# A change to a kernel

A Trainium2 kernel in Tile. Each change is traced through the code before it is run; then its result is given, and at the end why.

## The inputs

From the reference program:

~~~python
D_MODEL = 1024
BATCH = 1
SEQ = 1024
DEPTH = 2
DEC_BATCH = 8
DEC_SEQ = 1
PAST_LEN = 4096
PAGE_SIZE = 128
N_META = 16
N_A_LAYERS = DEPTH // 2
N_B_LAYERS = DEPTH - N_A_LAYERS
NORM_EPS = 1e-6
GDN_HEADS = 8
GDN_DK = 128
GDN_DV = 128
GDN_CONV = 4
GDN_CHUNK = 64
GDN_KEY = GDN_HEADS * GDN_DK
GDN_VAL = GDN_HEADS * GDN_DV
GDN_QKV = 2 * GDN_KEY + GDN_VAL
GDN_IN = GDN_QKV + GDN_VAL + 2 * GDN_HEADS
MLA_HEADS = 8
MLA_Q_LORA = 384
MLA_KV_LORA = 256
MLA_NOPE = 128
MLA_ROPE = 64
MLA_V = 128
MLA_SCALE = 1.0 / math.sqrt(MLA_NOPE + MLA_ROPE)
ROPE_THETA = 10000.0
Q_BLOCK = 128
D_FF = 2816
FFN_CONV = 3
kernel_name = 'yoco_gdn_mla_convffn_step'
~~~

The reference program's inputs, by name, type and shape:

~~~text
x_prompt: float32 [1, 1024, 1024]
x_sample: float32 [8, 1, 1024]
state_delta_S: float32 [1, 8, 8, 128, 128]
state_delta_conv: float32 [1, 8, 3, 3072]
state_ffn_conv: float32 [2, 8, 2, 5632]
cache_kv_latent: float32 [320, 128, 256]
cache_k_rope: float32 [320, 128, 64]
page_table: int32 [8, 32]
meta_tokens: float32 [16, 1024]
a_norm_pre: float32 [1, 1024]
a_norm_post: float32 [1, 1024]
a_w_in: float32 [1, 1024, 4112]
a_conv_w: float32 [1, 4, 3072]
a_log: float32 [1, 8]
a_dt_bias: float32 [1, 8]
a_out_norm: float32 [1, 128]
a_w_out: float32 [1, 1024, 1024]
kv_norm: float32 [1024]
kv_w_a: float32 [1024, 320]
kv_a_norm: float32 [256]
kv_w_uk: float32 [256, 8, 128]
kv_w_uv: float32 [256, 8, 128]
b_norm_pre: float32 [1, 1024]
b_norm_post: float32 [1, 1024]
b_w_q_a: float32 [1, 1024, 384]
b_q_a_norm: float32 [1, 384]
b_w_q_b: float32 [1, 384, 1536]
b_w_out: float32 [1, 1024, 1024]
f_norm_pre: float32 [2, 1024]
f_norm_post: float32 [2, 1024]
f_w_up: float32 [2, 1024, 5632]
f_conv_w: float32 [2, 3, 5632]
f_conv_b: float32 [2, 5632]
f_w_down: float32 [2, 2816, 1024]
~~~

## The kernel

This version passes the check below. Parts that the changes do not touch are left out, as marked.

~~~python
import heapq
import math
from contextlib import ExitStack
import numpy as np
import concourse.bass as bass
import concourse.tile as tile
from concourse import mybir
from concourse._compat import with_exitstack
F32 = mybir.dt.float32
F32R = mybir.dt.float32r
I32 = mybir.dt.int32
AF = mybir.ActivationFunctionType
ALU = mybir.AluOpType
AX = mybir.AxisListType
PSUM = bass.MemoryType.PSUM
DRAM = bass.MemoryType.DRAM
P = 128
D = 1024
KT = D // P
NS = 8
NM = 16
SEQ = 1024
NP = NM + SEQ
T = NS + NP
CH = [(0, 280), (280, 384), (664, 384)]
# ... lines 26 to 28 left out
H = 8
QKV = 3072
C = 116
NCK = 9
PADT = C * NCK
FF = 2816
NFT = FF // P
# ... lines 36 to 48 left out
def tile_step(ctx: ExitStack, tc: tile.TileContext, I, O, stop=None):
    nc = tc.nc
    V, A, G, PE, SP = nc.vector, nc.scalar, nc.gpsimd, nc.tensor, nc.sync
# ... lines 52 to 55 left out
    cp = ctx.enter_context(tc.tile_pool(name="const", bufs=1))
    xs_ = {}
    def open_x(nm, order=(0, 2, 1)):
        es = ExitStack()
        xp = es.enter_context(tc.tile_pool(name=nm, bufs=1, side="right", reuse_waits="tile"))
        xs_["es"] = es
        hl = {}
        for c in order:
            for x in "hl":
                hl[x, c] = xp.tile([P, KT, CH[c][1]], F32R, name=f"{nm}{x}{c}")
        return [hl["h", c] for c in range(3)], [hl["l", c] for c in range(3)]
    def open_acc():
        es = ExitStack()
        xp = es.enter_context(tc.tile_pool(name="acc", bufs=1, side="right", reuse_waits="tile"))
        xs_["acc"] = es
        return [xp.tile([P, KT, n], F32, name=f"acc{c}") for c, (_, n) in enumerate(CH)]
    dp = ctx.enter_context(tc.tile_pool(name="scratch", bufs=1, space=DRAM))
    wg = ctx.enter_context(tc.tile_pool(name="w", bufs=2, side="right"))
    ug = ctx.enter_context(tc.tile_pool(name="u", bufs=3, side="right"))
    mg = ctx.enter_context(tc.tile_pool(name="mm", bufs=2, space=PSUM))
    def utile(nm):
        return ug.tile([P, 388], F32, tag="u", name=nm)
    def mtile(nm):
        return mg.tile([P, 512], F32, tag="mm", name=nm)
    epst = cp.tile([P, 1], F32, name="epst")
    G.memset(epst, EPS)
    def rsqrt(dst, src, scale, n=P):
        A.activation(dst, src, AF.Ln, bias=epst[:n], scale=scale)
        A.activation(dst, dst, AF.Exp, scale=-0.5)
    ident = cp.tile([P, P], F32, name="ident")
    SP.dma_start(ident, I["c_ident"])
    ones = cp.tile([P, P], F32, name="ones")
    G.memset(ones, 1.0)
    xh, xl = open_x("xa", ORD)
    x_d = dp.tile([P, KT, T], F32, name="x_d")
    RS = cp.tile([P, T], F32, name="RS")
    vec = cp.tile([P, 80], F32, name="vec")
    vcol = {}
    fcv = cp.tile([P, 2, 4, 2 * NFT], F32, name="fcv")
    acv = cp.tile([P, 96], F32, name="acv")
    def load_tokens(xt, bi):
        if bi == 0:
            SP.dma_start(xt[0:NS, :], I["x_sample"].rearrange("b o d -> (b o) d"))
            SP.dma_start(xt[NS:NS + NM, :], I["meta_tokens"])
        else:
            SP.dma_start(xt, I["x_prompt"][0, 128 * (bi - 1):128 * bi, :])
    def act_set():
        tc.keep_in_program_order(A.preload_act_table_set("natural_log_exp_and_others"))
    def silu(*ts):
        for t in ts:
# ... lines 106 to 143 stand in the diff
            rsqrt(ss[:n], ss[:n], 1.0 / D, n)
            V.tensor_scalar(xt[:n], xt[:n], ss[:n], None, op0=ALU.mult)
# ... lines 146 to 152 stand in the diff
                V.tensor_tensor(xl[c][:, 4 * hf:4 * hf + 4, o:o + n], px[:, :, :n],
                                xh[c][:, 4 * hf:4 * hf + 4, o:o + n], op=ALU.subtract)
    def vc(nm, k=0):
        return vec[:, vcol[nm] + k:vcol[nm] + k + 1]
    def wsplit(pool, st, kt, m, fold, tag, out=None):
        if fold is not None:
            fo = vec[:, vcol[fold]:vcol[fold] + kt]
            G.tensor_tensor(st, st, bc(fo, [P, kt, m]), op=ALU.mult)
        if out is None:
            hi = pool.tile([P, KT * P], F32R, tag=tag + "h", name="wh")
            lo = pool.tile([P, KT * P], F32R, tag=tag + "l", name="wl")
        else:
            hi, lo = out(), out()
        hi, lo = (t[:, :kt * m].rearrange("p (k m) -> p k m", k=kt) for t in (hi, lo))
        A.copy(hi, st)
        V.tensor_tensor(lo, st, hi, op=ALU.subtract)
        return hi, lo
    def wprep(pool, src, kt, m, fold=None, tag="w", out=None):
        st = pool.tile([P, KT * P], F32, tag=tag + "s", name="ws", bufs=1)[:, :kt * m].rearrange("p (k m) -> p k m", k=kt)
        SP.dma_start(st, src)
        return wsplit(pool, st, kt, m, fold, tag, out)
    def mm3(ps, wh, wl, ah, al, start, stop):
        PE.matmul(ps, wh, ah, start=start, stop=False)
        PE.matmul(ps, wh, al, start=False, stop=False)
        PE.matmul(ps, wl, ah, start=False, stop=stop)
    def proj(ps, wh, wl, c):
        for k in range(KT):
            mm3(ps, wh[:, k, :], wl[:, k, :], xh[c][:, k, :], xl[c][:, k, :], k == 0, k == KT - 1)
    def stat(pp, aps, n, dst, dim):
        sm = utile("st_sum")
        for k, a in enumerate(aps):
            sq = utile("st_sq") if k else sm
            A.activation(sq[:, :n], a, AF.Square)
            if k:
                V.tensor_tensor(sm[:, :n], sm[:, :n], sq[:, :n], op=ALU.add)
        ps = pp("st_ps")
        PE.matmul(ps[:, :n], ones, sm[:, :n], start=True, stop=True)
        rsqrt(dst, ps[:, :n], 1.0 / dim)
    def boundary(pp, wide, c, wname, split=True, halves=False, store=False):
        t0, n = CH[c]
# ... lines 193 to 195 left out
        def add_sq(sm, k):
            sq = wide("sq") if k else sm
            A.activation(pair(sq), a_[:, k:k + 2, :], AF.Square)
            if k:
                V.tensor_tensor(sm[:, :2 * n], sm[:, :2 * n], sq[:, :2 * n], op=ALU.add)
        def finish(sm, out):
# ... lines 202 to 205 left out
            rsqrt(out, ps[:, :n], 1.0 / D)
        def residual(k):
            ts = wide("xr")
            ts = [(pair(ts[0]), slice(k, k + 2))] if len(ts) == 1 else [(t[:, :n], k + j) for j, t in enumerate(ts)]
            for t, ks in ts:
                if halves:
                    G.tensor_tensor(t, xh[c][:, ks, :], xl[c][:, ks, :], op=ALU.add)
# ... lines 213 to 215 left out
        r = utile("st_r")
        sm = wide("s0")
        for k in range(0, KT, 2):
            add_sq(sm, k)
        finish(sm, r[:, :n])
        for k in range(0, KT, 2):
            res = residual(k)
            V.tensor_tensor(a_[:, k:k + 2, :], a_[:, k:k + 2, :], r[:, :n].unsqueeze(1).to_broadcast([P, 2, n]), op=ALU.mult)
            for j in range(2):
                V.scalar_tensor_tensor(a_[:, k + j, :], a_[:, k + j, :], vc(wname, k + j), res[j],
                                       op0=ALU.mult, op1=ALU.add)
# ... lines 227 to 229 left out
        for k in range(0, KT, 2):
            A.copy(xh[c][:, k:k + 2, :], a_[:, k:k + 2, :])
            add_sq(sm, k)
            G.tensor_tensor(xl[c][:, k:k + 2, :], a_[:, k:k + 2, :], xh[c][:, k:k + 2, :], op=ALU.subtract)
# ... lines 234 to 236 left out
    def outp(w, src_d, groups, pool, p0, p1, first=False, skip=0, ob=4):
        def span(c):
            t0, n = CH[c]
            return (t0, n, 0) if c else (t0 + skip, n - skip, skip)
        def prep(g):
            return [wprep(wg, w[P * h:P * h + P, :].rearrange("p (k m) -> p k m", m=P), KT, P, out=out) for h, out in g]
        yield p0
        nxt = None
        tot, q0 = sum(len(g) for g in groups), p0
        for gi, g in enumerate(groups):
            ws = nxt or prep(g)
            dq = (p1 - p0) * len(g) / tot
            for ci, c in enumerate(ORD):
                t0, n, s = span(c)
                yield q0 + dq * ci / 3.0
                hl = []
                for h, _ in g:
                    t = utile("of")
                    SP.dma_start(t[:, :n], src_d[h][:, t0:t0 + n])
                    oh, ol = (pool.tile([P, 384], F32R, tag="og" + x, name="og" + x, bufs=ob)[:, :n] for x in "hl")
                    A.copy(oh, t[:, :n])
                    V.tensor_tensor(ol, t[:, :n], oh, op=ALU.subtract)
                    hl.append((oh, ol))
                for m in range(KT):
                    yield q0 + dq * (8 * ci + m) / 24.0
                    ps = mtile("psop")
                    for i in range(len(g)):
                        mm3(ps[:, :n], ws[i][0][:, m, :], ws[i][1][:, m, :], hl[i][0], hl[i][1], i == 0, i == len(g) - 1)
                    a = acc[c][:, m, s:]
                    if first and gi == 0:
                        A.copy(a, ps[:, :n])
                    else:
                        V.tensor_tensor(a, a, ps[:, :n], op=ALU.add)
                    if ci == 1 and m == 0 and gi + 1 < len(groups):
                        nxt = prep(groups[gi + 1])
            q0 += dq
    def dump(nm):
        with tc.tile_pool(name="dump", bufs=1) as pool:
            for c, (t0, n) in enumerate(CH):
                tt = pool.tile([P, KT, 384], F32, name="dumpt")
                V.tensor_tensor(tt[:, :, :n], xh[c], xl[c], op=ALU.add)
                SP.dma_start(O[nm][:, :, t0:t0 + n], tt[:, :, :n])
    og_d = [dp.tile([P, T], F32, name=f"og_d{h}") for h in range(H)]
    gcd = dp.tile([NCK * H, C], F32, name="gcd")
    egd = dp.tile([NS, H], F32, name="egd")
    ud = [dp.tile([4 * NCK, 32, 32], F32, name=f"ud{i}") for i in range(2)]
    xd = [dp.tile([4 * NCK, 32, 32], F32, name=f"xd{i}") for i in range(2)]
    LC = 32 + NP
# ... lines 285 to 294 stand in the diff
    bt = gp.tile([C, NCK, H], F32, name="bt")
    nbt = gp.tile([C, NCK, H], F32, name="nbt")
    gc = gp.tile([C, NCK, H], F32, name="gc")
    egc = gp.tile([C, NCK, H], F32, name="egc")
    etl = gp.tile([C, NCK, H], F32, name="etl")
    eg8 = gp.tile([NS, H], F32, name="eg8")
    neg8 = gp.tile([NS, H], F32, name="neg8")
    be8 = gp.tile([NS, H], F32, name="be8")
    egB = gp.tile([P, NS, H], F32, name="egB")
    X = gp.tile([C, NCK, C], F32, name="X")
    Tt = gp.tile([P, NCK, 64], F32, name="Tt")
    kqz = gp.tile([P, NS * 64], F32, name="kqz")
# ... lines 307 to 338 stand in the diff
            A.activation(tmp, tmp, AF.Exp)
# ... lines 340 to 359 stand in the diff
        A.activation(eg8, eg8, AF.Exp)
        V.tensor_scalar(neg8, eg8, -1.0, None, op0=ALU.mult)
        SP.dma_start(egd, eg8)
        SP.dma_start(egB, egd.rearrange("s h -> (s h)").partition_broadcast(P))
        ps1 = psA.tile([P, NCK, H], F32, tag="g", name="psgc")
        PE.matmul(ps1[:C], triu, gt, start=True, stop=True)
        V.tensor_copy(gc, ps1[:C])
        ps1 = psS.tile([P, NCK, H], F32, tag="s", name="psgl")
        PE.matmul(ps1[:C], ones[:C, :C], gt, start=True, stop=True)
        V.tensor_tensor(etl, ps1[:C], gc, op=ALU.subtract)
        A.activation(etl, etl, AF.Exp)
        A.activation(egc, gc, AF.Exp)
        A.activation(bt, ps[:C, :, 8:16], AF.Sigmoid)
        A.activation(be8, ps8[:NS, 8:16], AF.Sigmoid)
        act_set()
# ... lines 375 to 386 stand in the diff
        tiles += [(h, 0), (h, 1), (h, 2)] + ([(h - 1, 3)] if h else [])
    tiles.append((H - 1, 3))
    prepped = {}
    def prep(n):
        if n < len(tiles) and n not in prepped:
# ... lines 392 to 445 stand in the diff
        return t[:, 32 + C * k:32 + C * k + C]
    def sum_sq(dst, ps, g):
        sq = rp.tile([C, P], F32, tag="sq", name="sq")
        for i in range(3):
            A.activation(sq, ps[:C, i, :], AF.Square, accum_out=dst[:, 3 * g + i:3 * g + i + 1])
    def chunks(h, p0, p1):
        pos = lambda f: p0 + (p1 - p0) * f
        yield pos(0.0)
        hd = heads[h]
        qt, kt, vt = hd["q"], hd["k"], hd["v"]
        ps = psA.tile([P, 3, P], F32, tag="g", name="pscs")
        for ti in range(3):
            PE.transpose(ps[:11, ti, :], hd["cs"][:, ti, :], ident)
        csT = rp.tile([11, 3, P], F32, tag="qkv8", name="csT")
        A.copy(csT, ps[:11])
        SP.dma_start(O["s_delta_conv"][0, :, 2, :].rearrange("s (t c) -> s t c", t=3)[:, :, P * h:P * h + P], csT[0:8])
        SP.dma_start(O["p_delta_conv"][0, 0].rearrange("s (t c) -> s t c", t=3)[:, :, P * h:P * h + P], csT[8:11])
        ps = psA.tile([P, 3, P], F32, tag="g", name="psq8")
        for i, t in enumerate((qt, kt, vt)):
            PE.transpose(ps[:NS, i, :], t[:, 0:29:4], ident)
        qkv8 = hd["qkv8"] = rp.tile([NS, 3, P], F32, tag="qkv8", name="qkv8")
        A.copy(qkv8, ps[:NS])
        E = hd["E"] = hp.tile([C, NCK, C], F32, tag="E", name="E", bufs=2)
        KG = hp.tile([C, NCK, P], F32, tag="KG", name="KG")
        KL = hd["KL"] = hp.tile([C, NCK, P], F32, tag="KL", name="KL", bufs=2)
        U = hp.tile([C, NCK, C], F32, tag="U", name="U")
        ssk = rp.tile([C, NCK], F32, tag="ssk", name="ssk")
        ssq = rp.tile([C, NCK], F32, tag="ssq", name="ssq")
        egl = hd["egl"] = rp.tile([P, NCK], F32, tag="egl", name="egl")
        GCs = []
        for g in range(3):
            gs = slice(3 * g, 3 * g + 3)
            yield pos(0.02 + 0.10 * g)
            GC = rp.tile([P, 3, C], F32, tag="GC", name="GC", bufs=3)
            GCs.append(GC)
            SP.dma_start(GC, gcd.rearrange("(k h) c -> h k c", h=H)[h, gs, :].partition_broadcast(P))
            for i in range(3):
                k = 3 * g + i
                V.tensor_scalar(E[:, k, :], GC[:C, i, :], gc[:, k, h:h + 1], 0.0, op0=ALU.subtract, op1=ALU.min)
            A.activation(E[:, gs, :], E[:, gs, :], AF.Exp)
            G.tensor_tensor(E[:, gs, :], E[:, gs, :], triu.unsqueeze(1).to_broadcast([C, 3, C]), op=ALU.mult)
            A.activation(GC, GC, AF.Exp)
            G.tensor_copy(egl[:, gs], GC[:, :, C - 1])
            ps = psA.tile([P, 3, P], F32, tag="g", name="pstr")
            for i in range(3):
                PE.transpose(ps[:C, i, :], ck(kt, 3 * g + i), ident)
            sum_sq(ssk, ps, g)
            rk = rp.tile([C, 3], F32, tag="rk", name="rk")
            rsqrt(rk, ssk[:, gs], 1.0, C)
            Kh = rp.tile([C, 3, P], F32, tag="Kh", name="Kh")
            V.tensor_tensor(Kh, ps[:C], bc(rk, [C, 3, P]), op=ALU.mult)
            yield pos(0.05 + 0.10 * g)
            ps = psA.tile([P, 3, C], F32, tag="g", name="pskt")
            for i in range(3):
                PE.transpose(ps[:, i, :], Kh[:, i, :], ident[:C, :C])
            A.copy(kt[:, 32 + 3 * C * g:32 + 3 * C * (g + 1)], ps.rearrange("p a b -> p (a b)"))
            yield pos(0.08 + 0.10 * g)
            ps = psA.tile([P, 3, C], F32, tag="g", name="pskk")
            for i in range(3):
                PE.matmul(ps[:C, i, :], ck(kt, 3 * g + i), ck(kt, 3 * g + i), start=True, stop=True)
            for i in range(3):
                k = 3 * g + i
                V.scalar_tensor_tensor(U[:, k, :], ps[:C, i, :], bt[:, k, h:h + 1], E[:, k, :], op0=ALU.mult, op1=ALU.mult)
            G.tensor_tensor(KG[:, gs, :], Kh, bc(egc[:, gs, h], [C, 3, P]), op=ALU.mult)
            G.tensor_tensor(KL[:, gs, :], Kh, bc(etl[:, gs, h], [C, 3, P]), op=ALU.mult)
        yield pos(0.32)
        uds, xds = ud[h % 2], xd[h % 2]
        u4 = uds.rearrange("(b k) i j -> b i k j", b=4)
        for b, (b0, b1) in enumerate(BB):
            SP.dma_start(u4[b, :b1 - b0, :, :b1 - b0], U[b0:b1, :, b0:b1])
        ins = hp.tile([3 * NI, 32, 32], F32, tag="ins", name="ins")
        for q in range(3):
            SP.dma_start(ins[NI * q:NI * q + NI], uds)
        xs = rp.tile([3 * NI, 11, 32], F32, tag="xs", name="xs", bufs=1)
        SP.dma_start(xs, I["c_eye3"])
        for g in range(3):
            gs = slice(3 * g, 3 * g + 3)
            yield pos(0.33 + 0.04 * g)
            ps = psA.tile([P, 3, P], F32, tag="g", name="pstq")
            for i in range(3):
                PE.transpose(ps[:C, i, :], ck(qt, 3 * g + i), ident)
            sum_sq(ssq, ps, g)
            ps = psA.tile([P, 3, C], F32, tag="g", name="psqk")
            for i in range(3):
                PE.matmul(ps[:C, i, :], ck(kt, 3 * g + i), ck(qt, 3 * g + i), start=True, stop=True)
            V.tensor_tensor(E[:, gs, :], ps[:C], E[:, gs, :], op=ALU.mult)
            q3 = qt[:, 32 + 3 * C * g:32 + 3 * C * (g + 1)]
            G.tensor_tensor(q3, q3, GCs[g].rearrange("p a b -> p (a b)"), op=ALU.mult)
        frq = hd["frq"] = rp.tile([C, NCK], F32, tag="frq", name="frq")
        frq2 = hd["frq2"] = rp.tile([C, NCK], F32, tag="frq2", name="frq2")
        rsqrt(frq, ssq, 1.0, C)
        V.tensor_scalar(frq, frq, DKS, None, op0=ALU.mult)
        V.tensor_tensor(frq2, frq, frq, op=ALU.mult)
        Vt = hd["Vt"] = hp.tile([C, NCK, P], F32, tag="Vt", name="Vt")
        for g in range(3):
            ps = psA.tile([P, 3, P], F32, tag="g", name="psv")
            for i in range(3):
                PE.transpose(ps[:C, i, :], ck(vt, 3 * g + i), ident)
            A.copy(Vt[:, 3 * g:3 * g + 3, :], ps[:C])
        for j in range(31):
            yield pos(0.46 + 0.14 * j / 31)
            m, nr = 31 - j, j // 3 + 1
            tm = rp.tile([3 * NI, 176], F32, tag="tm", name="tm")
            t3 = tm[:, :nr * m].rearrange("p (k i) -> p k i", i=m)
# ... lines 550 to 612 left out
    def recur(h, p0, p1):
        pos = lambda f: p0 + (p1 - p0) * f
        yield pos(0.0)
        hd = heads[h]
        qt, E, uB, KL, wT = hd["q"], hd["E"], hd["Vt"], hd["KL"], hd["wT"]
        frq, frq2, egl, qkv8 = hd["frq"], hd["frq2"], hd["egl"], hd["qkv8"]
        S = None
        Ss = hp.tile([P, NS, P], F32, tag="Ss", name="Ss")
        SP.dma_start(Ss, I["state_delta_S"][0, :, h].rearrange("s k v -> k s v"))
        for g in range(3):
            gs = slice(3 * g, 3 * g + 3)
            pso = psB.tile([P, 3, P], F32, tag="o", name="pso")
            for i in range(3):
                yield pos(0.7 * (3 * g + i) / 9)
# ... lines 627 to 629 left out
                else:
                    p1_ = psS.tile([P, P], F32, tag="s", name="p1")
                    PE.matmul(p1_[:C, :], wT[:, k, :], S, start=True, stop=True)
                    PE.matmul(pso[:C, i, :], ck(qt, k), S, start=True, stop=False)
                    vn = rp.tile([C, P], F32, tag="vn", name="vn")
                    V.scalar_tensor_tensor(vn, p1_[:C, :], nbt[:, k, h:h + 1], uB[:, k, :], op0=ALU.mult, op1=ALU.add)
                p2 = psS.tile([P, P], F32, tag="s", name="p2")
                PE.matmul(p2, KL[:, k, :], vn, start=True, stop=True)
                PE.matmul(pso[:C, i, :], E[:, k, :], vn, start=(S is None), stop=True)
                Sn = rp.tile([P, P], F32, tag="S", name="S")
                if S is None:
                    A.copy(Sn, p2)
                else:
                    V.scalar_tensor_tensor(Sn, S, egl[:, k:k + 1], p2, op0=ALU.mult, op1=ALU.add)
                S = Sn
            f = rp.tile([C, 3], F32, tag="f", name="f")
            sq = rp.tile([C, P], F32, tag="sq", name="sqo")
# ... lines 647 to 651 left out
            on = rp.tile([C, 3, P], F32, tag="on", name="on", bufs=1)
            V.tensor_tensor(on, pso[:C], bc(f, [C, 3, P]), op=ALU.mult)
            ps = psB.tile([P, 3 * C], F32, tag="o", name="psot")
            for i in range(3):
                PE.transpose(ps[:, C * i:C * i + C], on[:, i, :], ident[:C, :C])
            n = 3 * C if g < 2 else NP - 6 * C
            o0 = NS + 3 * C * g
            og = rp.tile([P, 3 * P], F32, tag="on", name="og", bufs=1)
            V.scalar_tensor_tensor(og[:, :n], ps[:, :n], vc("a_out"), hd["z"][:, o0:o0 + n], op0=ALU.mult, op1=ALU.mult)
            SP.dma_start(og_d[h][:, o0:o0 + n], og[:, :n])
        SP.dma_start(O["p_delta_S"][0, 0, h], S)
        yield pos(0.72)
        sq = rp.tile([NS, 2, P], F32, tag="sq8", name="sq8", bufs=1)
        s2 = rp.tile([NS, 2], F32, tag="s28", name="s28")
# ... lines 666 to 670 left out
        yield pos(0.75)
        ps = psB.tile([P, 2, NS], F32, tag="o", name="ps8t")
        for i in range(2):
            PE.transpose(ps[:, i, :], qkv8[:, i, :], ident[:NS, :NS])
        V.tensor_copy(kqz[:, 0:65 * 7 + 1:65], ps[:, 1, :])
        V.tensor_copy(kqz[:, 32:32 + 65 * 7 + 1:65], ps[:, 0, :])
        yield pos(0.78)
        p8 = psS.tile([P, P], F32, tag="s", name="p8")
        for s in range(NS):
            PE.matmul(p8[:64, :], kqz[:, 64 * s:64 * s + 64], Ss[:, s, :], start=(s == 0), stop=(s == NS - 1))
        vn = rp.tile([NS, P], F32, tag="vn", name="vn8")
        V.scalar_tensor_tensor(vn, p8[0:NS, :], neg8[:, h:h + 1], qkv8[:, 2, :], op0=ALU.mult, op1=ALU.add)
# ... lines 683 to 685 left out
        vr = hp.tile([P, NS, P], F32, tag="ins", name="vr")
        SP.dma_start(vr, vd.rearrange("s v -> (s v)").partition_broadcast(P).rearrange("p (s v) -> p s v", s=NS))
        o8 = rp.tile([NS, P], F32, tag="vn", name="o8")
        A.activation(o8, p8[32:32 + NS, :], AF.Copy)
        V.tensor_scalar(o8, o8, eg8[:, h:h + 1], None, op0=ALU.mult)
        qk = rp.tile([NS, 1], F32, tag="qk8", name="qk8")
        V.tensor_tensor(sq[:, 0, :], qkv8[:, 0, :], qkv8[:, 1, :], op=ALU.mult)
        V.tensor_reduce(qk, sq[:, 0, :], axis=AX.X, op=ALU.add)
        V.scalar_tensor_tensor(o8, vn, qk, o8, op0=ALU.mult, op1=ALU.add)
        A.activation(sq[:, 0, :], o8, AF.Square, accum_out=qk)
        rsqrt(qk, qk, 1.0 / P, NS)
        V.tensor_scalar(o8, o8, qk, None, op0=ALU.mult)
        yield pos(0.85)
        ps = psB.tile([P, NS], F32, tag="o", name="pso8")
        PE.transpose(ps, o8, ident[:NS, :NS])
        og8 = rp.tile([P, NS], F32, tag="og8", name="og8")
        V.scalar_tensor_tensor(og8, ps, vc("a_out"), hd["z"][:, 0:NS], op0=ALU.mult, op1=ALU.mult)
        SP.dma_start(og_d[h][:, 0:NS], og8)
        for s in range(NS):
            if s % 2 == 0:
                yield pos(0.9 + 0.01 * s)
            V.tensor_scalar(vr[:, s, :], vr[:, s, :], kqz[:, 65 * s:65 * s + 1], None, op0=ALU.mult)
            V.scalar_tensor_tensor(Ss[:, s, :], Ss[:, s, :], egB[:, s, h:h + 1], vr[:, s, :], op0=ALU.mult, op1=ALU.add)
        SP.dma_start(O["s_delta_S"][0, :, h].rearrange("s k v -> k s v"), Ss)
    def merge(*streams):
        q = []
        for i, g in enumerate(streams):
            q.append((next(g), i, g))
        heapq.heapify(q)
        while q:
            _, i, g = heapq.heappop(q)
            try:
                heapq.heappush(q, (next(g), i, g))
            except StopIteration:
# ... lines 720 to 726 stand in the diff
        merge(*streams)
    def tail_a():
        nonlocal acc, ogp
        yield 0.3
        xs_["es"].close()
        acc = open_acc()
        ogp = esr.enter_context(tc.tile_pool(name="ogt", bufs=4, side="right", reuse_waits="tile"))
        yield from outp(w, og_d, (((0, None), (1, None)), ((2, wxt), (3, wxt))), ogp, 0.3, 1.0, True)
    def wxt():
        return ogp.tile([P, D], F32R, tag="wx", name="wx", bufs=4)
    def tail_b():
        for bi, (t0, n) in enumerate(BLK):
            yield 0.05 + 0.4 * bi / 9
            xt = zp.tile([P, T], F32, tag="z", name="xt", bufs=2)[:, :D]
            load_tokens(xt, bi)
            for k0 in range(0, KT, 3):
                q = min(3, KT - k0)
                px = psA.tile([P, 3, P], F32, tag="g", name="pxr")
                for k in range(q):
                    PE.transpose(px[:, k, :n], xt[:n, (k0 + k) * P:(k0 + k + 1) * P], ident[:n, :n])
                xo = utile("xo")[:, :3 * P].rearrange("p (a b) -> p a b", a=3)
                A.copy(xo[:, :q, :n], px[:, :q, :n])
                SP.dma_start(x_d[:, k0:k0 + q, t0:t0 + n], xo[:, :q, :n])
    acc = ogp = None
    esr = ExitStack()
    w = I["a_w_out"][0]
    merge(inproj(len(tiles) - 1, len(tiles), 0, 0.3), chunks(H - 1, 0, 1), recur(H - 2, 0, 1), tail_a())
    merge(recur(H - 1, 0, 1), tail_b(), outp(w, og_d, (((4, None), (5, None)),), ogp, 0.1, 1.0))
    if stop == "og":
        esr.close()
        xs_["acc"].close()
        es.close()
        for h in range(H):
            SP.dma_start(O["dbg"][h], og_d[h])
# ... lines 761 to 763 left out
    es.close()
    xh, xl = open_x("xf")
    def boundaries(wname):
        with ExitStack() as es:
            bp = es.enter_context(tc.tile_pool(name="bnd", bufs=1, reuse_waits="tile"))
            xp = es.enter_context(tc.tile_pool(name="bxr", bufs=2, reuse_waits="tile"))
            stp = es.enter_context(tc.tile_pool(name="bst", bufs=2, space=PSUM, reuse_waits="tile"))
            def wide(nm):
                if nm == "xr":
                    return [xp.tile([P, 768], F32, tag=nm, name=nm)]
                return bp.tile([P, 768], F32, tag=nm, name=nm, bufs=1 if nm[1].isdigit() else 2)
            for c in ORD:
                boundary(lambda nm: stp.tile([P, 512], F32, tag="st", name=nm), wide, c, wname, store=(c == 0))
    boundaries("a_post")
    if stop == "xa":
        dump("dbg")
        xs_["es"].close()
        xs_["acc"].close()
        return
    def ffn(l, last):
        GR = 2
        NG = NFT // GR
        with ExitStack() as es:
            def pool(nm, bufs, **kw):
                return es.enter_context(tc.tile_pool(name=nm, bufs=bufs, reuse_waits="tile", **kw))
            gp = pool("fg", 2 * GR)
# ... lines 790 to 793 left out
            dnp = pool("fdn", 4, space=PSUM)
            stp = pool("fst", 2, space=PSUM)
            LW = 24 + NP
            stT = fp.tile([P, 2 * NFT, 16], F32, name="fstT")
            for g in range(0, 2 * NFT, 8):
                q = min(8, 2 * NFT - g)
                srow = fup.tile([16, 8 * P], F32, tag=f"y{g // 8 % 2}", name="fsrow", bufs=1)
                SP.dma_start(srow[:, :P * q], I["state_ffn_conv"][l, :, :, P * g:P * (g + q)].rearrange("s r c -> (s r) c"))
                ps = stp.tile([P, 512], F32, tag="tr", name="fpst")
                for j in range(q):
                    PE.transpose(ps[:, 16 * j:16 * j + 16], srow[:, P * j:P * j + P], ident[:16, :16])
                V.tensor_copy(stT[:, g:g + q, :], ps[:, :16 * q].rearrange("p (a b) -> p a b", b=16))
            SP.dma_start(O["s_ffn_conv"][l, :, 0, :], I["state_ffn_conv"][l, :, 1, :])
            def up_begin(tl):
                wh, wl = wprep(wg, I["f_w_up"][l, :, P * tl:P * tl + P].rearrange("(k p) m -> p k m", p=P), KT, P,
                               fold=f"f_pre{l}")
                u = fup.tile([P, 26 + NP], F32, tag="u", name="fu")
                us = u[:, 0:24].rearrange("p (s r) -> p s r", r=3)
                G.tensor_copy(us[:, :, 0:2], stT[:, tl, :].rearrange("p (s r) -> p s r", r=2))
                G.memset(u[:, 24:26], 0.0)
                return wh, wl, u, us
            def up_mm(st, c):
                wh, wl, u, us = st
                t0, n = CH[c]
                ps = mtile("fps")
                proj(ps[:, :n], wh, wl, c)
                if c == 0:
                    V.tensor_tensor(us[:, :, 2], ps[:, 0:NS], RS[:, 0:NS], op=ALU.mult)
# ... lines 822 to 824 left out
            def up_end(st, tl, cs, slot):
                wh, wl, u, us = st
                G.tensor_copy(cs[:, slot, 0:8], us[:, :, 2])
                G.tensor_copy(cs[:, slot, 8:10], u[:, 24 + NP:26 + NP])
                y = fup.tile([P, LW], F32, tag=f"y{slot // GR}", name="fy", bufs=1)
                A.activation(y, u[:, 0:LW], AF.Identity, scale=fcv[:, l, 0, tl:tl + 1], bias=fcv[:, l, 3, tl:tl + 1])
                for j in range(1, 3):
                    V.scalar_tensor_tensor(y, u[:, j:j + LW], fcv[:, l, j, tl:tl + 1], y, op0=ALU.mult, op1=ALU.add)
# ... lines 833 to 905 left out
            for g in range(NG):
                cs = sp.tile([P, 2 * GR, 10], F32, tag="cs", name="fcs")
# ... lines 908 to 940 left out
    es = ExitStack()
    ukr = es.enter_context(tc.tile_pool(name="mlas", bufs=1, reuse_waits="tile"))
# ... lines 943 to 961 left out
    mp = emp.enter_context(tc.tile_pool(name="mla", bufs=1, reuse_waits="tile"))
# ... lines 963 to 973 left out
    def rope(u, t0, n, tmp=utile):
# ... lines 975 to 980 left out
    with ExitStack() as e2:
        trp = e2.enter_context(tc.tile_pool(name="kvtr", bufs=3, space=PSUM, reuse_waits="tile"))
        stp = e2.enter_context(tc.tile_pool(name="kvst", bufs=2, space=PSUM, reuse_waits="tile"))
# ... lines 984 to 986 left out
        def lat_begin(j):
# ... lines 988 to 992 left out
            src = wkv[:, :, P * j:P * j + P] if j < 2 else \
# ... lines 994 to 1006 left out
                V.scalar_tensor_tensor(a, a, vc("kv_a", m), r[:, :n], op0=ALU.mult, op1=ALU.mult)
# ... lines 1008 to 1025 left out
                V.scalar_tensor_tensor(qal[:, m, t0:t0 + n], a, vc("b_qa", m), qah[:, m, t0:t0 + n], op0=ALU.mult, op1=ALU.subtract)
# ... lines 1027 to 1042 left out
        for bi, (t0, n) in enumerate(BLK):
            c = [i for i, (a, m) in enumerate(CH) if a <= t0 < a + m][0]
            o = t0 - CH[c][0]
            pt = trp.tile([P, 3 * P], F32, tag="tr", name="kvt")
# ... lines 1047 to 1059 left out
    with ExitStack() as e2:
        ap = e2.enter_context(tc.tile_pool(name="at", bufs=2, reuse_waits="tile"))
        sp = e2.enter_context(tc.tile_pool(name="ats", bufs=3, reuse_waits="tile"))
        scp = e2.enter_context(tc.tile_pool(name="atsc", bufs=2, space=PSUM, reuse_waits="tile"))
        opp = e2.enter_context(tc.tile_pool(name="ato", bufs=2, space=PSUM, reuse_waits="tile"))
# ... lines 1065 to 1072 left out
        def heads_in(h, p0, p1):
            hd = at[h]
            even = h % 2 == 0
            units = []
            def weights():
# ... lines 1078 to 1086 left out
                pt = mtile("ukt")
                for k in range(2):
                    PE.transpose(pt[:, P * k:P * k + P], st[:, 3 + k, :], ident)
                hd["ukT"] = sp.tile([P, 256], F32, tag="ukT", name="ukT", bufs=2)
                A.copy(hd["ukT"], pt[:, :256])
                hd["qnh"] = ap.tile([P, T], F32R, tag="qnh", name="qnh")
                hd["qnl"] = ap.tile([P, T], F32R, tag="qnl", name="qnl")
                hd["knh"] = ap.tile([P, T], F32R, tag="knh", name="knh")
                hd["knl"] = ap.tile([P, T], F32R, tag="knl", name="knl")
# ... lines 1096 to 1098 left out
            def q_mm(k0, c):
                t0, n = CH[c]
                wh, wl = hd["w"]
# ... lines 1102 to 1127 left out
            def keys(c):
                t0, n = CH[c]
                wh, wl = hd["w"]
# ... lines 1131 to 1161 left out
        def attend():
# ... lines 1163 to 1193 left out
                pp = sp.tile([C, NP], F32, tag="P", name="P")
# ... lines 1195 to 1203 left out
            def mix(h, i, k4, st):
# ... lines 1205 to 1207 left out
                pt = mtile("ptr")[:, :4 * C].rearrange("p (a b) -> p a b", a=4)
# ... lines 1209 to 1256 left out
    with ExitStack() as e2:
        dc = e2.enter_context(tc.tile_pool(name="dc", bufs=1, reuse_waits="tile"))
        krp = e2.enter_context(tc.tile_pool(name="dkr", bufs=2, reuse_waits="tile"))
        cpg = e2.enter_context(tc.tile_pool(name="dcp", bufs=4, reuse_waits="tile"))
        ogp = e2.enter_context(tc.tile_pool(name="ogt", bufs=8, reuse_waits="tile"))
        sp = e2.enter_context(tc.tile_pool(name="ds", bufs=2, reuse_waits="tile"))
        trp = e2.enter_context(tc.tile_pool(name="dtr", bufs=3, space=PSUM, reuse_waits="tile"))
        scp = e2.enter_context(tc.tile_pool(name="dsc", bufs=2, space=PSUM, reuse_waits="tile"))
        pvp = e2.enter_context(tc.tile_pool(name="dpv", bufs=1, space=PSUM, reuse_waits="tile"))
# ... lines 1266 to 1272 left out
        def cache_unit(b, gp):
# ... lines 1274 to 1281 left out
            for gg in range(2):
                pt = dtr("dkt")
# ... lines 1284 to 1287 left out
            for k in range(2):
                yield
                cT = sp.tile([P, 4, 512], F32, tag="cT", name="cT")
                for gg in range(2):
                    for hf in range(2):
                        pt = dtr("dct_")
# ... lines 1294 to 1316 left out
            pt = dtr("dpt")
# ... lines 1318 to 1330 left out
            nm = sp.tile([P, 1], F32, tag="nm", name="nm")
# ... lines 1332 to 1466 left out
def kernel(**inputs):
# ... lines 1468 to 1472 left out
    I, O, feed = {}, {}, {}
    for n, a in arrays.items():
        feed[f"in_{n}_dram"] = a
        I[n] = nc.dram_tensor(f"in_{n}_dram", a.shape, mybir.dt.from_np(a.dtype), kind="ExternalInput").ap()
    for n, shape in _OUTS:
        O[n] = nc.dram_tensor(f"out_{n}_dram", shape, F32, kind="ExternalOutput").ap()
# ... lines 1479 to 1482 left out
~~~

## The check

Each version is built for the chip and then run in the instruction-level simulator with its race detector on. The run must end, and the outputs must be finite and agree with the reference within bounds. A version can fail by a data race, a semaphore race, a deadlock, NaN or inf, wrong values, a read of memory that it has not written, or a refusal by the build. The simulator fills memory that was never written with NaN and refuses most reads of bytes that still belong to an earlier tile. Tile gives a tile its slot at its first write; tiles of one tag take their slots in the order in which the code first writes them, while other ready work may be reordered; a deadlock over slots is found when the kernel is built.

## Change 1, to the kernel above

~~~diff
--- before.py
+++ after.py
@@ -106,38 +106,33 @@
             A.activation(t, t, AF.Silu)
         act_set()
     A.preload_act_table_set("natural_log_exp_and_others")
-    with tc.tile_pool(name="init", bufs=2) as ip, tc.tile_pool(name="initps", bufs=2, space=PSUM) as ipp:
+    with tc.tile_pool(name="init", bufs=2, reuse_waits="tile") as ip, \
+            tc.tile_pool(name="initps", bufs=2, space=PSUM, reuse_waits="tile") as ipp:
         rows = ip.tile([P, P], F32, name="rows", bufs=1)
-        r = 0
-        for nm, ap, k in [
-            ("a_pre", I["a_norm_pre"][0], 8), ("a_post", I["a_norm_post"][0], 8), ("kv", I["kv_norm"], 8),
-            ("b_pre", I["b_norm_pre"][0], 8), ("b_post", I["b_norm_post"][0], 8),
-            ("f_pre0", I["f_norm_pre"][0], 8), ("f_pre1", I["f_norm_pre"][1], 8),
-            ("f_post0", I["f_norm_post"][0], 8), ("f_post1", I["f_norm_post"][1], 8),
-            ("a_out", I["a_out_norm"][0], 1), ("b_qa", I["b_q_a_norm"][0], 3), ("kv_a", I["kv_a_norm"], 2),
-        ]:
-            SP.dma_start(rows[r:r + k, :], ap.rearrange("(k p) -> k p", p=P))
-            vcol[nm] = r
-            r += k
-        pt = ipp.tile([P, P], F32, name="pt")
-        PE.transpose(pt[:, :r], rows[:r, :], ident[:r, :r])
-        V.tensor_copy(vec[:, :r], pt[:, :r])
         arow = ip.tile([96, P], F32, name="arow", bufs=1)
-        SP.dma_start(arow, I["a_conv_w"][0].rearrange("j (t p) -> (j t) p", p=P))
-        pt = ipp.tile([P, P], F32, name="pt")
-        PE.transpose(pt[:, :96], arow, ident[:96, :96])
-        V.tensor_copy(acv, pt[:, :96])
-        for l in range(2):
-            for j in range(4):
-                frow = ip.tile([2 * NFT, P], F32, name="frow")
-                src = I["f_conv_w"][l, j] if j < 3 else I["f_conv_b"][l]
-                SP.dma_start(frow, src.rearrange("(t p) -> t p", p=P))
-                pt = ipp.tile([P, P], F32, name="pt")
-                PE.transpose(pt[:, :2 * NFT], frow, ident[:2 * NFT, :2 * NFT])
-                V.tensor_copy(fcv[:, l, j, :], pt[:, :2 * NFT])
+        def params():
+            r = 0
+            for nm, ap, k in [
+                ("a_pre", I["a_norm_pre"][0], 8), ("a_post", I["a_norm_post"][0], 8), ("kv", I["kv_norm"], 8),
+                ("b_pre", I["b_norm_pre"][0], 8), ("b_post", I["b_norm_post"][0], 8),
+                ("f_pre0", I["f_norm_pre"][0], 8), ("f_pre1", I["f_norm_pre"][1], 8),
+                ("f_post0", I["f_norm_post"][0], 8), ("f_post1", I["f_norm_post"][1], 8),
+                ("a_out", I["a_out_norm"][0], 1), ("b_qa", I["b_q_a_norm"][0], 3), ("kv_a", I["kv_a_norm"], 2),
+            ]:
+                A.dma_start(rows[r:r + k, :], ap.rearrange("(k p) -> k p", p=P))
+                vcol[nm] = r
+                r += k
+            A.dma_start(arow, I["a_conv_w"][0].rearrange("j (t p) -> (j t) p", p=P))
+            pt = ipp.tile([P, 2, P], F32, name="pt", bufs=1)
+            PE.transpose(pt[:, 0, :r], rows[:r, :], ident[:r, :r])
+            V.tensor_copy(vec[:, :r], pt[:, 0, :r])
+            PE.transpose(pt[:, 1, :96], arow, ident[:96, :96])
+            V.tensor_copy(acv, pt[:, 1, :96])
         for bi, (t0, n) in enumerate(BLK):
-            xt = ip.tile([P, D], F32, name="xt", bufs=3)
+            xt = ip.tile([P, D], F32, name="xt", bufs=4)
             load_tokens(xt, bi)
+            if bi == 1:
+                params()
             sqt = ip.tile([P, D], F32, name="sqt", bufs=1)
             ss = ip.tile([P, 1], F32, name="ss")
             A.activation(sqt[:n], xt[:n], AF.Square, accum_out=ss[:n])
@@ -146,7 +141,7 @@
             c = [i for i, (a, m) in enumerate(CH) if a <= t0 < a + m][0]
             o = t0 - CH[c][0]
             for hf in range(2):
-                px = ipp.tile([P, 4, P], F32, name="px", bufs=3)
+                px = ipp.tile([P, 4, P], F32, name="px", bufs=4)
                 for k in range(4):
                     PE.transpose(px[:, k, :n], xt[:n, (4 * hf + k) * P:(4 * hf + k + 1) * P], ident[:n, :n])
                 A.copy(xh[c][:, 4 * hf:4 * hf + 4, o:o + n], px[:, :, :n])
@@ -285,10 +280,10 @@
     BB = [(0, 32), (32, 64), (64, 96), (96, C)]
     NI = 4 * NCK
     es = ExitStack()
-    gp = es.enter_context(tc.tile_pool(name="gconst", bufs=1))
-    psA = es.enter_context(tc.tile_pool(name="gps", bufs=3, space=PSUM))
-    psS = es.enter_context(tc.tile_pool(name="gsq", bufs=2, space=PSUM))
-    psB = es.enter_context(tc.tile_pool(name="gso", bufs=1, space=PSUM))
+    gp = es.enter_context(tc.tile_pool(name="gconst", bufs=1, reuse_waits="tile"))
+    psA = es.enter_context(tc.tile_pool(name="gps", bufs=3, space=PSUM, reuse_waits="tile"))
+    psS = es.enter_context(tc.tile_pool(name="gsq", bufs=2, space=PSUM, reuse_waits="tile"))
+    psB = es.enter_context(tc.tile_pool(name="gso", bufs=1, space=PSUM, reuse_waits="tile"))
     triu = gp.tile([C, C], F32, name="triu")
     SP.dma_start(triu, I["c_triu"])
     stT = gp.tile([P, 24, 24], F32, name="stT")
@@ -307,32 +302,44 @@
     G.memset(X, 0.0)
     G.memset(Tt, 0.0)
     G.memset(kqz, 0.0)
-    with tc.tile_pool(name="gab", bufs=1) as ab:
+    zp = es.enter_context(tc.tile_pool(name="gz", bufs=2, reuse_waits="tile"))
+    hp = es.enter_context(tc.tile_pool(name="ghead", bufs=1, reuse_waits="tile"))
+    rp = es.enter_context(tc.tile_pool(name="ggrp", bufs=2, reuse_waits="tile"))
+    def gates():
+        yield 0.05
         for i in range(2):
             SP.dma_start(ud[i].rearrange("a b c -> a (b c)"), X[:NI].rearrange("p a b -> p (a b)")[:, 0:1024])
-        gmask = ab.tile([C, NCK, H], F32, name="gmask")
+        scr = hp.tile([P, NCK * C], F32, tag="U", name="gscr")
+        def part(o, n, w):
+            return scr[:n, o:o + w]
+        def gtile(o):
+            return part(72 * o, C, 72).rearrange("p (a b) -> p a b", b=H)
+        gmask = gtile(0)
         SP.dma_start(gmask, I["c_gmask"])
-        dtb = ab.tile([P, H], F32, name="dtb")
+        dtb = part(288, P, H)
         SP.dma_start(dtb, I["a_dt_bias"][0].partition_broadcast(P))
-        nea = ab.tile([P, H], F32, name="nea")
+        nea = part(296, P, H)
         SP.dma_start(nea, I["a_log"][0].partition_broadcast(P))
         A.activation(nea, nea, AF.Exp)
         V.tensor_scalar(nea, nea, -1.0, None, op0=ALU.mult)
-        abT = ab.tile([2 * H, NS + PADT], F32, name="abT")
-        G.memset(abT[:, T:], 0.0)
-        wh, wl = wprep(ab, I["a_w_in"][0, :, 4096:4112].rearrange("(k p) m -> p k m", p=P), KT, 16, fold="a_pre", tag="ab")
-        for c, (t0, n) in enumerate(CH):
-            ps = mtile("psab")
-            proj(ps[:16, :n], wh, wl, c)
-            A.copy(abT[:, t0:t0 + n], ps[:16, :n])
         for g in range(6):
-            srow = ab.tile([24, 512], F32, tag="srow", name="srow", bufs=2)
+            yield 0.1 + 0.025 * g
+            srow = hp.tile([24, 512], F32, tag="KL", name="srow", bufs=2)
             SP.dma_start(srow, I["state_delta_conv"][0, :, :, 512 * g:512 * g + 512].rearrange("s r c -> (s r) c"))
             ps = psA.tile([P, 512], F32, tag="g", name="psst")
             for j in range(4):
                 PE.transpose(ps[:, 24 * j:24 * j + 24], srow[:, P * j:P * j + P], ident[:24, :24])
             V.tensor_copy(stT[:, 4 * g:4 * g + 4, :], ps[:, :96].rearrange("p (a b) -> p a b", b=24))
         SP.dma_start(O["s_delta_conv"][0, :, 0:2, :], I["state_delta_conv"][0, :, 1:3, :])
+        abT = hp.tile([2 * H, NS + PADT], F32, tag="KG", name="abT")
+        G.memset(abT[:, T:], 0.0)
+        wh, wl = wprep(wg, I["a_w_in"][0, :, 4096:4112].rearrange("(k p) m -> p k m", p=P), KT, 16, fold="a_pre",
+                       out=lambda: hp.tile([P, KT * 16], F32R, tag="E", name="wab", bufs=2))
+        for c, (t0, n) in enumerate(CH):
+            yield 0.25 + 0.15 * c
+            ps = psA.tile([P, 512], F32, tag="g", name="psab")
+            proj(ps[:16, :n], wh, wl, c)
+            A.copy(abT[:, t0:t0 + n], ps[:16, :n])
         def softplus_g(g, x, tmp):
             V.tensor_scalar(tmp, x, -1.0, None, op0=ALU.mult)
             V.tensor_tensor(tmp, tmp, x, op=ALU.min)
@@ -340,20 +347,21 @@
             V.tensor_scalar(tmp, tmp, 1.0, None, op0=ALU.add)
             A.activation(tmp, tmp, AF.Ln)
             V.scalar_tensor_tensor(g, x, 0.0, tmp, op0=ALU.max, op1=ALU.add)
-        gt = ab.tile([C, NCK, H], F32, name="gt")
+        yield 0.6
+        gt = gtile(1)
         ps = psA.tile([P, NCK, 16], F32, tag="g", name="psabt")
         for k in range(NCK):
             PE.transpose(ps[:C, k, :], abT[:, NS + C * k:NS + C * k + C], ident[:16, :16])
         ps8 = psA.tile([P, 16], F32, tag="g", name="psab8")
         PE.transpose(ps8[:NS, :], abT[:, 0:NS], ident[:16, :16])
-        xa = ab.tile([C, NCK, H], F32, name="xa")
-        tmp = ab.tile([C, NCK, H], F32, name="abtmp")
+        xa = gtile(2)
+        tmp = gtile(3)
         V.tensor_tensor(xa, ps[:C, :, 0:8], dtb[:C].unsqueeze(1).to_broadcast([C, NCK, H]), op=ALU.add)
         softplus_g(gt, xa, tmp)
         V.tensor_tensor(gt, gt, nea[:C].unsqueeze(1).to_broadcast([C, NCK, H]), op=ALU.mult)
         V.tensor_tensor(gt, gt, gmask, op=ALU.mult)
-        x8 = ab.tile([NS, H], F32, name="x8")
-        t8 = ab.tile([NS, H], F32, name="t8")
+        x8 = part(304, NS, H)
+        t8 = part(312, NS, H)
         V.tensor_tensor(x8, ps8[:NS, 0:8], dtb[:NS], op=ALU.add)
         softplus_g(eg8, x8, t8)
         V.tensor_tensor(eg8, eg8, nea[:NS], op=ALU.mult)
@@ -375,12 +383,19 @@
         V.tensor_scalar(nbt, bt, -1.0, None, op0=ALU.mult)
         ps = psA.tile([P, C], F32, tag="g", name="psgct")
         PE.transpose(ps[:NCK * H, :], gc.rearrange("c k h -> c (k h)"), ident[:C, :C])
-        gcT = ab.tile([NCK * H, C], F32, name="gcT")
+        gcT = part(320, NCK * H, C)
         V.tensor_copy(gcT, ps[:NCK * H, :])
         SP.dma_start(gcd, gcT)
-    zp = es.enter_context(tc.tile_pool(name="gz", bufs=2))
-    hp = es.enter_context(tc.tile_pool(name="ghead", bufs=1))
-    rp = es.enter_context(tc.tile_pool(name="ggrp", bufs=2))
+    def late_params():
+        for l in range(2):
+            for j in range(4):
+                yield 0.3 + 0.08 * (4 * l + j)
+                frow = rp.tile([2 * NFT, P], F32, tag="tm", name="frow")
+                src = I["f_conv_w"][l, j] if j < 3 else I["f_conv_b"][l]
+                SP.dma_start(frow, src.rearrange("(t p) -> t p", p=P))
+                pt = psA.tile([P, 2 * NFT], F32, tag="g", name="pfr")
+                PE.transpose(pt, frow, ident[:2 * NFT, :2 * NFT])
+                V.tensor_copy(fcv[:, l, j, :], pt)
     heads = [{} for _ in range(H)]
     tiles = []
     for h in range(H):
@@ -392,54 +407,59 @@
             h, ti = tiles[n]
             col = 1024 * ti + P * h
             prepped[n] = wprep(wg, I["a_w_in"][0, :, col:col + P].rearrange("(k p) m -> p k m", p=P), KT, P, fold="a_pre")
+    live = {}
     def inproj(n0, n1, p0, p1):
-        for n in range(n0, n1):
+        units = [(n, c) for n in range(n0, n1) for c in range(3)]
+        if n0 == 0:
+            units = [(n, c) for c in range(3) for n in range(2)] + units[6:]
+        for i, (n, c) in enumerate(units):
             h, ti = tiles[n]
             hd = heads[h]
             tl = 8 * ti + h
-            last = None
-            for c, (t0, m) in enumerate(CH):
-                yield p0 + (p1 - p0) * (3 * (n - n0) + c) / (3.0 * (n1 - n0))
-                if c == 0:
-                    prep(n)
-                    wh, wl = prepped.pop(n)
-                    if ti == 3:
-                        z = hd["z"] = zp.tile([P, T], F32, tag="z", name="z", bufs=2)
-                    else:
-                        if ti == 0:
-                            hd["cs"] = rp.tile([P, 3, 11], F32, tag="cs", name="cs")
-                        cs = hd["cs"]
-                        y = hd["qkv"[ti]] = hp.tile([P, 32 + PADT], F32, tag="qkv", name="qkv"[ti], bufs=6)
-                ps = mtile("psu")
-                proj(ps[:, :m], wh, wl, c)
-                if c == 0:
-                    prep(n + 1)
+            t0, m = CH[c]
+            yield p0 + (p1 - p0) * i / len(units)
+            if c == 0:
+                prep(n)
                 if ti == 3:
-                    A.copy(z[:, t0:t0 + m], ps[:, :m])
-                    if c == 2:
-                        silu(z)
-                    continue
-                u = utile("u")
-                if c == 0:
-                    us = u[:, 0:32].rearrange("p (s r) -> p s r", r=4)
-                    G.tensor_copy(us[:, :, 0:3], stT[:, tl, :].rearrange("p (s r) -> p s r", r=3))
-                    G.memset(u[:, 32:35], 0.0)
-                    V.tensor_copy(us[:, :, 3], ps[:, 0:NS])
-                    A.copy(u[:, 35:35 + m - NS], ps[:, NS:m])
-                    G.tensor_copy(cs[:, ti, 0:8], us[:, :, 3])
-                    L, o = 32 + m - NS, 0
+                    y = hd["z"] = zp.tile([P, T], F32, tag="z", name="z", bufs=2)
                 else:
-                    G.tensor_copy(u[:, 0:3], last)
-                    A.copy(u[:, 3:3 + m], ps[:, :m])
-                    L, o = m, 24 + t0
-                last = u[:, L:L + 3]
+                    if ti == 0:
+                        hd["cs"] = rp.tile([P, 3, 11], F32, tag="cs", name="cs")
+                    y = hd["qkv"[ti]] = hp.tile([P, 32 + PADT], F32, tag="qkv", name="qkv"[ti], bufs=6)
+                live[n] = prepped.pop(n) + (y, None)
+            wh, wl, y, last = live[n]
+            ps = mtile("psu")
+            proj(ps[:, :m], wh, wl, c)
+            if c == 0:
+                prep(n + 1)
+            if ti == 3:
+                A.copy(y[:, t0:t0 + m], ps[:, :m])
                 if c == 2:
-                    G.tensor_copy(cs[:, ti, 8:11], last)
-                A.activation(y[:, o:o + L], u[:, 0:L], AF.Copy, scale=acv[:, tl:tl + 1])
-                for j in range(1, 4):
-                    V.scalar_tensor_tensor(y[:, o:o + L], u[:, j:j + L], acv[:, 24 * j + tl:24 * j + tl + 1], y[:, o:o + L],
-                                           op0=ALU.mult, op1=ALU.add)
-            if ti < 3:
+                    silu(y)
+                continue
+            cs = hd["cs"]
+            u = utile("u")
+            if c == 0:
+                us = u[:, 0:32].rearrange("p (s r) -> p s r", r=4)
+                G.tensor_copy(us[:, :, 0:3], stT[:, tl, :].rearrange("p (s r) -> p s r", r=3))
+                G.memset(u[:, 32:35], 0.0)
+                V.tensor_copy(us[:, :, 3], ps[:, 0:NS])
+                A.copy(u[:, 35:35 + m - NS], ps[:, NS:m])
+                G.tensor_copy(cs[:, ti, 0:8], us[:, :, 3])
+                L, o = 32 + m - NS, 0
+            else:
+                G.tensor_copy(u[:, 0:3], last)
+                A.copy(u[:, 3:3 + m], ps[:, :m])
+                L, o = m, 24 + t0
+            last = u[:, L:L + 3]
+            live[n] = wh, wl, y, last
+            if c == 2:
+                G.tensor_copy(cs[:, ti, 8:11], last)
+            A.activation(y[:, o:o + L], u[:, 0:L], AF.Copy, scale=acv[:, tl:tl + 1])
+            for j in range(1, 4):
+                V.scalar_tensor_tensor(y[:, o:o + L], u[:, j:j + L], acv[:, 24 * j + tl:24 * j + tl + 1], y[:, o:o + L],
+                                       op0=ALU.mult, op1=ALU.add)
+            if c == 2:
                 silu(y[:, :LC])
                 G.memset(y[:, LC:], 0.0)
     def ck(t, k):
@@ -720,7 +740,9 @@
                 pass
     for h in range(H):
         streams = [inproj(4 * h - (h > 0), 4 * h + 3, 0, 1)]
-        if h > 0:
+        if h == 0:
+            streams += [gates(), late_params()]
+        else:
             streams.append(chunks(h - 1, 0, 1))
         if h > 1:
             streams.append(recur(h - 2, 0, 0.8))
~~~

### Trace

1. The hunks, in order.
- Init: both pools gain `reuse_waits="tile"`. The parameter loads move into `params()`, called at `bi == 1` on the A queue. `pt` becomes one [P, 2, P] tile, the `frow` loads leave, and `xt` goes to 4 buffers.
- `px` goes from 3 to 4 buffers.
- `gp`, `psA`, `psS`, `psB` gain `reuse_waits="tile"`.
- `zp`, `hp`, `rp` open earlier. The `gab` block becomes generator `gates()`, with scratch in `hp` tags U, KL, KG, E and weight staging in `wg`. It contains the writes of `stT`.
- `gmask`, `gt`, `xa`, `tmp`, `x8`, `t8`, `gcT` become column ranges of `scr`.
- `late_params()` loads `fcv` through `rp` tag "tm" and `psA` tag "g".
- `inproj` is rewritten over `units`, with a `live` dictionary. For `n0 == 0` tiles 0 and 1 alternate.
- The h == 0 merge gains `gates()` and `late_params()`.

2. Init PSUM. `pt` takes 1024 bytes, one bank. `px` is 4 × 128 × 4 = 2048 bytes, so 4 banks. With 2 for "mm" the sum is 7 of the 8 banks the Trainium skill's PSUM page gives. The second transpose shares `pt`'s bank with the first copy. Both accesses are of one tile, so Tile puts them in order, and neither transpose accumulates. This fits.

3. `params()` contents. The row counts are 9 × 8 + 1 + 3 + 2 = 78, inside `rows` [128, 128] and `vec` [P, 80]. `PE.transpose(pt[:, 0, :r], rows[:r, :], ...)` reads exactly the 78 loaded rows. `vcol` is filled at trace time, before the first `fold="a_pre"`. Issuing plain DMAs from ScalarE is legal HWDGE by the DMA page. Nothing is read too early here.

4. Do the `scr` ranges overlap? gmask 0–71, gt 72–143, xa 144–215, tmp 216–287, dtb 288–295, nea 296–303, x8 304–311, t8 312–319, gcT 320–435. They are disjoint and within 1044 columns. The tile is 4176 bytes, equal to U's [C, NCK, C]. `srow` (2048) fits KL (4608), `abT` (1052 × 4 = 4208) fits KG (4608), `wab` (512) fits E (4176), and `frow` (512) fits tm (704). No slot grows.

5. Is there a cycle over weight slots? At unit (0,0), `prep(0)` and `prep(1)` fill both "wh" slots. Unit (1,0) calls `prep(n + 1)`, so `prep(2)` wants tile 0's slot while units (0,1) and (0,2) are still to be traced. Those two matmul groups read wh0, `xh` and `xl`, and need no wh2. "ws" has one buffer: ws2 waits for wh2, and the staging in `gates()` waits behind ws2. By itself this is delay; whether work that wh0's release needs also sits behind that staging depends on `stT`, taken up in step 7.

6. The "u" tag has 3 slots. The sequence is u00, u10, u01, u11, u02, u12. u11 takes u00's slot, and u00's last reader is `G.tensor_copy(u[:, 0:3], last)` into u01, traced before u11. u02 takes u10's slot after u11 has copied from it. u12 follows u01 in the same way. `live[n] = wh, wl, y, last` keeps each tile's own `last`. The alternation is consistent.

7. Who writes `stT` before its first read? It is allocated in `gp` at `stT = gp.tile([P, 24, 24], ...)`. The lines after it are all printed: `bt` to `kqz`, then memsets of `X`, `Tt` and `kqz`. None writes `stT`. Its only visible writer is now inside `gates()`: `V.tensor_copy(stT[:, 4 * g:4 * g + 4, :], ...)`.
`merge` first calls `next(g)` on each stream. `inproj` yields 0 + 1 × 0/9 = 0, `gates()` yields 0.05, and `late_params()` yields 0.3. The heap pops (0, 0, inproj), and `next(g)` runs the whole body of unit (0,0) up to the yield at 1/9 = 0.111. That body has n = 0, ti = 0, tl = 0, c = 0, and traces `G.tensor_copy(us[:, :, 0:3], stT[:, tl, :]...)`. The body of `gates()` has not run a line past its first yield. The read of `stT[:, 0, :]` therefore precedes every write of `stT` in the traced program. Dependencies follow program order, so the later copy can only become a write after this read.

8. The following trips. `gates()` pops at 0.05 and runs to 0.1, then g = 0 writes columns 0–3 and it yields 0.125. `inproj` pops at 0.111 with n = 1, tl = 8, and reads `stT[:, 8, :]`. Column 8 belongs to g = 2, traced after the yield at 0.15. That read is early as well. Unit (2,0), at 6/9, reads column 16, which g = 4 writes after 0.2, so it is in order. Two of the three first reads have no producer. Step 5's cycle question is secondary, because the read in unit (0,0) waits on no writer.

9. Remaining places. In `gates()`, `abT`'s columns 0–1031 come from the three projections, 1032 onward from the memset. `gc`, `bt`, `egc`, `etl` are read by `chunks(0)` only in the h = 1 merge, after `gates()` has ended. `fcv` is read only in `ffn`. `late_params()` yields up to 0.86 and finishes in the same merge. In the stage after init, PSUM still adds 3 + 2 + 1 + 2 = 8 banks.

10. Weighing. The slot layouts, PSUM sums and alternating order hold. The early reads of `stT` depend on no schedule, since the trace order itself puts them ahead of the writes. The bytes were never written for that tile: they are NaN fill or leftovers of the closed init pool. The expected first failure is a read of unwritten or foreign memory at the first `stT` copy in `inproj`. NaN reaching the convolution output is the nearest alternative, and a build objection to a tile read before its first write comes next.

Verdict before the run: it reads memory that it has not written, or goes out of bounds (chance of passing: 4 in 100).

### Result

The version read memory that it had not written, or went out of bounds.

~~~text
RuntimeError: Attempt to read data for sbuf tensor stT_345 (id: 49) accessed memory that's potentially conflicting with
  - rows_96 (line 111, id: 19)
  - arow_97 (line 112, id: 20)
~~~

## Trying a fix

Step 7 found it. `stT_345` (id 49) is the tile that unit (0,0) reads before `gates()` writes it; `rows_96` (id 19) and `arow_97` (id 20) are the init leftovers of step 10. All 24 columns, including step 8's early column 8, must be written before `merge`.

~~~diff
--- before.py
+++ after.py
@@ -306,4 +306,11 @@
     hp = es.enter_context(tc.tile_pool(name="ghead", bufs=1, reuse_waits="tile"))
     rp = es.enter_context(tc.tile_pool(name="ggrp", bufs=2, reuse_waits="tile"))
+    for g in range(6):
+        srow = hp.tile([24, 512], F32, tag="KL", name="srow", bufs=2)
+        SP.dma_start(srow, I["state_delta_conv"][0, :, :, 512 * g:512 * g + 512].rearrange("s r c -> (s r) c"))
+        ps = psA.tile([P, 512], F32, tag="g", name="psst")
+        for j in range(4):
+            PE.transpose(ps[:, 24 * j:24 * j + 24], srow[:, P * j:P * j + P], ident[:24, :24])
+        V.tensor_copy(stT[:, 4 * g:4 * g + 4, :], ps[:, :96].rearrange("p (a b) -> p a b", b=24))
     def gates():
         yield 0.05
@@ -323,12 +330,4 @@
         A.activation(nea, nea, AF.Exp)
         V.tensor_scalar(nea, nea, -1.0, None, op0=ALU.mult)
-        for g in range(6):
-            yield 0.1 + 0.025 * g
-            srow = hp.tile([24, 512], F32, tag="KL", name="srow", bufs=2)
-            SP.dma_start(srow, I["state_delta_conv"][0, :, :, 512 * g:512 * g + 512].rearrange("s r c -> (s r) c"))
-            ps = psA.tile([P, 512], F32, tag="g", name="psst")
-            for j in range(4):
-                PE.transpose(ps[:, 24 * j:24 * j + 24], srow[:, P * j:P * j + P], ident[:24, :24])
-            V.tensor_copy(stT[:, 4 * g:4 * g + 4, :], ps[:, :96].rearrange("p (a b) -> p a b", b=24))
         SP.dma_start(O["s_delta_conv"][0, :, 0:2, :], I["state_delta_conv"][0, :, 1:3, :])
         abT = hp.tile([2 * H, NS + PADT], F32, tag="KG", name="abT")
~~~

The six copies write all 24 columns of `stT` before any stream is traced, so every read in `inproj` has a producer. Tags, slots and the eight PSUM banks stay as they were. The gate weights are now staged before `prep(2)`, so they no longer wait behind `ws2`. What remains is a second fault that the early stop hid, in the aliased `scr` ranges or the mixed dtypes of tag "E"; the printed order shows none. Chance of passing: 86 in 100.

The patched version passed the check.

The run confirms that `stT` has its producers in time and that nothing else fails; the patched version was not run on a chip. The patch cures the fault. "must be written before `merge`" is too wide: only columns 0 and 8 were read early, so g = 0 and g = 2 would do. Moving all six loads gives up their interleaving with `inproj`, and `gates()` now reaches its weight staging at its first pop.

## Why change 1 failed

Tile derives dependencies from the traced order, and in a merged program the heap in `merge` fixes that order, not the place of a generator in the source. Before the change, the loads of `stT` were straight-line code ahead of the first `merge`, so every read in `inproj` had its producer. By the code, a chip would be harmed: the first convolution columns of tiles 0 and 1 would take leftover bytes (not run).

The trace in hindsight. The forecast was right, and step 7 decided it with the priming values 0 and 0.05. Step 8 holds as well: column 8 is early and column 16 is in order. Step 9 has a wrong split, without effect on the verdict: T is 8 + 1040 = 1048, so the projections fill columns 0–1047 of `abT` and the memset fills 1048–1051, not 0–1031 and 1032 onward. All 1052 columns are still written. Step 5 left the weight-slot question open. The failing version answers it: a deadlock over slots is found when the kernel is built, and that version was built and ran. The patched version traces the staging in `gates()` ahead of `prep(2)`, so it does not test that order again. Step 10 left NaN fill or leftovers open; the message shows leftovers of the init pool among the bytes read.

To carry over. When straight-line setup moves into a generator merged by priority with its consumers, run the heap until the last of the moved writes is traced, and check that each read comes after the writes of the bytes that it reads, because Tile orders accesses by traced order. Columns that are read later may be written later, as column 16 was.
